# A change to a kernel

A Trainium2 kernel in Tile. Each change is traced through the code before it is run; then its result is given, and at the end why.

## The inputs

From the reference program:

~~~python
D_MODEL = 2048
BATCH = 1
SEQ = 128
DEPTH = 1
DEC_BATCH = 1
DEC_SEQ = 512
PAST_LEN = 128
GRID_W = 64
D_MIX = D_MODEL
D_A = D_MIX // 2
HEAD_A = 64
N_HEADS_A = D_A // HEAD_A
D_B = D_MIX - D_A
N_GROUPS_B = 8
HEAD_B = D_B // N_GROUPS_B
CHUNK = 128
DECAY_LORA = 64
A_LORA = 64
GATE_LORA = 160
C_SHIFT = 3 * D_A + DECAY_LORA + A_LORA + GATE_LORA
P_IN = C_SHIFT + 2 * D_B
D_FF = -(-8 * D_MODEL // (3 * 256)) * 256
RMS_EPS = 1e-6
GN_EPS = HEAD_A * 1e-5
LN_EPS = 1e-5
F32 = jnp.float32
kernel_name = 'hymba_rwkv7_gmlp_flow_step'
_drawn_inputs = setup_inputs
def setup_inputs(seed: int = 0) -> dict:
    key = jax.random.key(seed)
    ks = jax.random.split(key, 32)
    nrm = lambda k, shape, s: jax.random.normal(k, shape, F32) * s
    L = DEPTH
    return {
        'x_prompt': nrm(ks[0], (BATCH, SEQ, D_MODEL), 1.0),
        'x_sample': nrm(ks[1], (DEC_BATCH, DEC_SEQ, D_MODEL), 1.0),
        'state_rwkv': nrm(ks[2], (DEC_BATCH, DEPTH, 2, N_HEADS_A, HEAD_A, HEAD_A), 1.0),
        'c': nrm(ks[3], (DEC_BATCH, D_MODEL), 1.0),
        'c_ctx': nrm(ks[4], (D_MODEL,), 1.0),
        'w_mod': nrm(ks[5], (L, D_MODEL, 6 * D_MODEL), 0.5 * D_MODEL ** -0.5),
        'b_mod': nrm(ks[6], (L, 6 * D_MODEL), 0.02),
        'norm1_g': 1.0 + nrm(ks[7], (L, D_MODEL), 0.05),
        'w_in': nrm(ks[8], (L, D_MODEL, P_IN), D_MODEL ** -0.5),
        'mu_shift': jax.random.uniform(ks[9], (L, 4, C_SHIFT), F32, 0.0, 0.5),
        'w0': jax.random.uniform(ks[10], (L, 2, D_A), F32, -4.0, 1.0),
        'w2': nrm(ks[11], (L, 2, DECAY_LORA, D_A), 0.5 * DECAY_LORA ** -0.5),
        'a0': nrm(ks[12], (L, 2, D_A), 0.5),
        'a2': nrm(ks[13], (L, 2, A_LORA, D_A), 0.5 * A_LORA ** -0.5),
        'g2': nrm(ks[14], (L, GATE_LORA, D_A), GATE_LORA ** -0.5),
        'k_k': 0.85 + nrm(ks[15], (L, D_A), 0.05),
        'k_a': 1.0 + nrm(ks[16], (L, D_A), 0.05),
        'r_k': nrm(ks[17], (L, N_HEADS_A, HEAD_A), 0.1),
        'gn_w': 1.0 + nrm(ks[18], (L, N_HEADS_A, HEAD_A), 0.05),
        'gn_b': nrm(ks[19], (L, N_HEADS_A, HEAD_A), 0.02),
        'gmlp_ln_g': 1.0 + nrm(ks[20], (L, N_GROUPS_B, HEAD_B), 0.05),
        'gmlp_ln_b': nrm(ks[21], (L, N_GROUPS_B, HEAD_B), 0.02),
        'w_spatial': nrm(ks[22], (L, N_GROUPS_B, CHUNK, CHUNK), CHUNK ** -0.5),
        'b_spatial': 1.0 + nrm(ks[23], (L, N_GROUPS_B, CHUNK), 0.05),
        'w_out': nrm(ks[24], (L, D_MIX, D_MODEL), D_MIX ** -0.5),
        'norm2_g': 1.0 + nrm(ks[25], (L, D_MODEL), 0.05),
        'w_ffn_gate': nrm(ks[26], (L, D_MODEL, D_FF), D_MODEL ** -0.5),
        'w_ffn_up': nrm(ks[27], (L, D_MODEL, D_FF), D_MODEL ** -0.5),
        'w_ffn_down': nrm(ks[28], (L, D_FF, D_MODEL), D_FF ** -0.5),
        'final_norm_g': 1.0 + nrm(ks[29], (D_MODEL,), 0.05),
    }
def setup_inputs(seed=0):
    import zlib
    import numpy as np
    out = dict(_drawn_inputs(seed))
    spreads = {}
    factors = {'gn_w': 7.082,
     'gn_b': 21.765,
     'gmlp_ln_g': 7.976,
     'gmlp_ln_b': 31.368,
     'b_spatial': 7.773,
     'norm2_g': 4.023}
    for name, (base, spread) in spreads.items():
        noise = np.random.default_rng([zlib.crc32(name.encode()), seed]).standard_normal(out[name].shape)
        drawn = base * np.exp(spread * noise) if base else spread * noise
        out[name] = __import__('jax').numpy.asarray(drawn.astype(out[name].dtype))
    for name, factor in factors.items():
        out[name] = (out[name] * factor).astype(out[name].dtype)
    return out
~~~

## The kernel

This version passes the check below. Parts that the changes do not touch are left out, as marked.

~~~python
import math
from contextlib import ExitStack
import concourse.bass as bass
import concourse.tile as tile
from concourse import mybir
from concourse.masks import make_identity
from concourse._compat import with_exitstack
F32 = mybir.dt.float32
F32R = mybir.dt.float32r
BF16 = mybir.dt.bfloat16
AF = mybir.ActivationFunctionType
ALU = mybir.AluOpType
AX = mybir.AxisListType
PSUM = bass.MemoryType.PSUM
DRAM = bass.MemoryType.DRAM
P = 128
D = 2048
KB = D // P
T = 640
NT = T // P
HALF = T // 2
CH = 64
NCH = T // CH
SEG = ((0, 256, 0), (256, 384, 1), (384, 640, 0))
LATC = [0, 1, 2, 3, 6, 7, 8, 9]
CTXC = [4, 5]
DA = 1024
NPAIR = DA // P
CSH = 3360
DFF = 5632
NFF = DFF // P
RMS_EPS = 1e-6
GN_EPS = 64 * 1e-5
LN_EPS = 1e-5
KAP = math.exp(-0.5)
GC0 = math.sqrt(2.0 / math.pi)
GC1 = 0.044715
C_MU = 0
# ... lines 39 to 42 left out
C_KK = 140
C_KA = 148
C_RK = 156
C_GW = 164
C_GB = 172
C_N1 = 180
C_N2 = 196
NPRM = 212
@with_exitstack
def flow_step(ctx: ExitStack, tc, x_prompt, x_sample, state_rwkv, c, c_ctx, w_mod, b_mod,
              norm1_g, w_in, mu_shift, w0, w2, a0, a2, g2, k_k, k_a, r_k, gn_w, gn_b,
              gmlp_ln_g, gmlp_ln_b, w_spatial, b_spatial, w_out, norm2_g, w_ffn_gate,
              w_ffn_up, w_ffn_down, final_norm_g, y_prompt, y_sample, new_state, dbg=None):
    nc = tc.nc
    V, S, G, TE = nc.vector, nc.scalar, nc.gpsimd, nc.tensor
    dbg = dbg or {}
    def dump(name, ap):
        if name in dbg:
            nc.sync.dma_start(dbg[name], ap)
    def xrows(t):
        return x_prompt[0] if t == 2 else x_sample[0, (t - t // 3) * P:(t - t // 3 + 1) * P, :]
    def yrows(t):
        return y_prompt[0] if t == 2 else y_sample[0, (t - t // 3) * P:(t - t // 3 + 1) * P, :]
    cp = ctx.enter_context(tc.tile_pool(name="const", bufs=1))
    dp = ctx.enter_context(tc.tile_pool(name="dram", bufs=1, space=DRAM))
    ident = cp.tile([P, P], F32, name="ident")
    make_identity(nc, ident)
    I2 = cp.tile([P, CH], F32, name="I2")
    for h in range(2):
        s = slice(CH * h, CH * h + CH)
        V.tensor_copy(I2[s, :], ident[s, s])
    scan1 = cp.tile([P, T], BF16, name="scan1")
    V.memset(scan1, 1.0)
    mask = cp.tile([P, P], F32, name="mask")
    V.tensor_tensor_scan(out=mask[:, CH:P], data0=scan1[:, :CH], data1=I2, initial=0.0,
                         op0=ALU.mult, op1=ALU.add)
    V.tensor_sub(mask[:, 0:CH], mask[:, CH:P], I2)
    V.memset(scan1.rearrange("p (c t) -> p c t", t=CH)[:, :, 0:1], 0.0)
    bones = cp.tile([P, P], F32, name="bones")
# ... lines 82 to 84 left out
    mhalf = cp.tile([P, 1], F32, name="mhalf")
    G.memset(mhalf, -0.5)
    def rsqrt(out, in_):
        G.tensor_tensor(out=out, in0=in_, in1=mhalf.to_broadcast(list(in_.shape)), op=ALU.pow)
    prm = cp.tile([P, NPRM], F32, name="prm")
    wa = cp.tile([P, T], F32, name="wa")
    gs1 = cp.tile([P, T], F32, name="gs1")
    mix = cp.tile([P, 1024], F32, name="mix")
    gs2 = mix[96:128, 0:T]
    modc = {g: cp.tile([P, KB, 2], F32, name=f"modc{g}") for g in (3, 4)}
    cT = cp.tile([P, KB, 2], F32, name="cT")
    d_mod = dp.tile([6, 2, D], F32, name="d_mod")
    d_o = dp.tile([KB, P, T], F32, name="d_o")
    d_x1 = dp.tile([T, D], F32, name="d_x1")
    d_rkv = dp.tile([3, NPAIR, P, T], F32, name="d_rkv")
    d_vt = dp.tile([NPAIR, 2, T, P], F32, name="d_vt")
    d_yr = dp.tile([NPAIR, T, P], F32, name="d_yr")
    c3 = lambda ap: ap.rearrange("(c t) v -> c t v", t=CH)
    d_y = dp.tile([NPAIR, 2, T, P], F32, name="d_y")
    d_p = dp.tile([KB, P, T], F32, name="d_p")
    st = ctx.enter_context(tc.tile_pool(name="st", bufs=3, side="right"))
    def split(src, nk):
        n = 512 // nk
        raw = st.tile([P, nk, n], F32, tag="raw", name="raw", bufs=2)
        nc.sync.dma_start(raw, src.rearrange("(k p) n -> p k n", p=P))
        hi = st.tile([P, nk, n], F32R, tag="hi", name="hi")
        lo = st.tile([P, nk, n], F32R, tag="lo", name="lo")
        S.copy(hi, raw)
        V.tensor_sub(lo, raw, hi.bitcast(F32))
        return hi, lo
    def stationary(w, col, xh, xl, pool):
        out = []
        for q in range(4):
            hi, lo = split(w[q * 512:(q + 1) * 512, col:col + P], 4)
            for hf in range(2):
                s = slice(HALF * hf, HALF * hf + HALF)
                if q == 0:
                    out.append(pool.tile([P, HALF], F32, tag="big", name="big"))
                ps = out[hf]
                for k in range(4):
                    kb = 4 * q + k
                    TE.matmul(ps, hi[:, k, :], xh[:, kb, s], start=(kb == 0), stop=False)
                    TE.matmul(ps, hi[:, k, :], xl[:, kb, s], start=False, stop=False)
                    TE.matmul(ps, lo[:, k, :], xh[:, kb, s], start=False, stop=(kb == KB - 1))
        return out
    def mod_group(wpool, spool, pspool, g):
        pm = pspool.tile([P, 512], F32, tag="pmod", name=f"pm{g}")
        bm = spool.tile([P, 512], F32, tag="bm", name="bm")
        for j in range(4):
            for v in range(2):
                nc.scalar.dma_start(bm[32 * j + v:32 * j + v + 1, :],
                                    b_mod[:, g * D + 512 * j:g * D + 512 * j + 512])
        for kb in range(KB):
            wt = wpool.tile([P, D], F32, tag="wmod", name="wt")
            nc.sync.dma_start(wt, w_mod[0, kb * P:(kb + 1) * P, g * D:(g + 1) * D])
            for j in range(4):
                TE.matmul(pm[32 * j:32 * j + 2, :], cT[:, kb, :], wt[:, 512 * j:512 * j + 512],
                          start=(kb == 0), stop=(kb == KB - 1), tile_position=(0, 32 * j))
        ms = spool.tile([P, 512], F32, tag="modsb", name=f"ms{g}")
        G.memset(ms, 0.0)
        for j in range(4):
            V.tensor_add(ms[32 * j:32 * j + 2, :], pm[32 * j:32 * j + 2, :], bm[32 * j:32 * j + 2, :])
        return ms
    def mod_cols(pspool, ms, out):
        pt = pspool.tile([P, 4, P], F32, tag="pt", name="ptm")
        for cb in range(4):
            TE.transpose(pt[:, cb, :], ms[:, cb * P:(cb + 1) * P], ident)
        src = pt.rearrange("p cb (j r) -> p j cb r", r=32)
        for v in range(2):
            V.tensor_copy(out.rearrange("p (j cb) v -> p j cb v", cb=4)[:, :, :, v],
                          src[:, :, :, v])
    def mod_rows(ms, g):
        for j in range(4):
            nc.sync.dma_start(d_mod[g, :, 512 * j:512 * j + 512], ms[32 * j:32 * j + 2, :])
    hp = ExitStack()
    hpool = hp.enter_context(tc.tile_pool(name="hpool", bufs=1))
    h_hi = hpool.tile([P, KB, T], F32R, name="h_hi")
    h_lo = hpool.tile([P, KB, T], F32R, name="h_lo")
    with ExitStack() as ph:
        wmp = ph.enter_context(tc.tile_pool(name="wmp", bufs=3))
        p0 = ph.enter_context(tc.tile_pool(name="p0", bufs=1))
        p0b = ph.enter_context(tc.tile_pool(name="p0b", bufs=2))
        ps0 = ph.enter_context(tc.tile_pool(name="ps0", bufs=2, space=PSUM))
        crow = p0.tile([32, P], F32, name="crow")
        nc.scalar.dma_start(crow[0:16, :], c.rearrange("o (r p) -> (o r) p", p=P))
        nc.scalar.dma_start(crow[16:32, :], c_ctx.rearrange("(r p) -> r p", p=P))
        th0 = p0.tile([32, P], F32, name="th0")
        S.activation(th0, crow, AF.Tanh, scale=0.5)
        V.tensor_scalar(th0, th0, 0.5, 0.5, op0=ALU.mult, op1=ALU.add)
        V.tensor_mul(crow, crow, th0)
        pc = ps0.tile([P, 4, P], F32, tag="pt", name="pc")
        TE.transpose(pc[:, 0, 0:32], crow, ident[0:32, 0:32])
        V.tensor_copy(cT[:, :, 0], pc[:, 0, 0:16])
        V.tensor_copy(cT[:, :, 1], pc[:, 0, 16:32])
        rowA = p0.tile([P, P], F32, name="rowA")
        rowB = p0.tile([P, P], F32, name="rowB")
# ... lines 181 to 183 left out
        for m in range(4):
# ... lines 185 to 188 left out
            nc.scalar.dma_start(rowA[C_MU3 + m:C_MU3 + m + 1, 0:32], mu_shift[0, m:m + 1, 3328:3360])
        for off, src in ((C_W0, w0[0].rearrange("d (r p) -> (d r) p", p=P)),
                         (C_A0, a0[0].rearrange("d (r p) -> (d r) p", p=P)),
                         (C_KK, k_k[0].rearrange("(r p) -> r p", p=P)),
# ... lines 193 to 197 left out
                         (C_N2, norm2_g[0].rearrange("(r p) -> r p", p=P))):
            nc.scalar.dma_start(rowB[off - nA:off - nA + src.shape[0], :], src)
        pp = ps0.tile([P, 4, P], F32, tag="pt", name="pp")
        TE.transpose(pp[:, 0, :], rowA, ident)
        TE.transpose(pp[:, 1, :], rowB, ident)
        V.tensor_copy(prm[:, 0:nA], pp[:, 0, 0:nA])
        V.tensor_copy(prm[:, nA:NPRM], pp[:, 1, 0:NPRM - nA])
        xnT = p0.tile([P, KB, T], F32, name="xnT")
        for t in range(NT):
            xt = p0b.tile([P, D], F32, name="xt")
            nc.scalar.dma_start(xt, xrows(t))
            junk = ps0.tile([P, D], F32, name="junk", bufs=1)
            ss = p0b.tile([P, 1], F32, name="ss")
            S.activation(junk, xt, AF.Square, accum_out=ss)
            V.tensor_scalar(ss, ss, 1.0 / D, RMS_EPS, op0=ALU.mult, op1=ALU.add)
            rs = p0b.tile([P, 1], F32, name="rs")
            rsqrt(rs, ss)
            V.tensor_scalar_mul(xt, xt, rs[:, 0:1])
            for q in range(4):
                pt = ps0.tile([P, 4, P], F32, tag="pt", name="ptx")
                for b in range(4):
                    TE.transpose(pt[:, b, :], xt[:, (4 * q + b) * P:(4 * q + b + 1) * P], ident)
                V.tensor_copy(xnT[:, 4 * q:4 * q + 4, t * P:(t + 1) * P], pt)
        mc = {}
        for g in (1, 0):
            ms = mod_group(wmp, p0b, ps0, g)
            mc[g] = p0.tile([P, KB, 2], F32, name=f"mc{g}")
            mod_cols(ps0, ms, mc[g])
        A1 = p0.tile([P, KB, 2], F32, name="A1")
        V.tensor_scalar_add(A1, mc[1], 1.0)
        V.tensor_tensor(out=A1, in0=A1,
                        in1=prm[:, C_N1:C_N1 + KB].unsqueeze(2).to_broadcast([P, KB, 2]), op=ALU.mult)
        for kb in range(KB):
            hf = p0b.tile([P, T], F32, name="hf")
# ... lines 232 to 237 left out
    RQ = nc.sync
    pbx = ExitStack()
    pb = pbx.enter_context(tc.tile_pool(name="pb", bufs=3, space=PSUM))
    bk = hp.enter_context(tc.tile_pool(name="bk", bufs=1))
    def in_block(col):
        return stationary(w_in[0], col, h_hi, h_lo, pb)
    c0l = bk.tile([P, 27], F32, name="c0l")
    c0c = bk.tile([P, 27], F32, name="c0c")
    def mucol(m, b):
        col = C_MU + 24 * m + b if b < 24 else (C_MU2 + 2 * m + b - 24 if b < 26 else C_MU3 + m)
        return prm[:, col:col + 1]
    for (dst, a, n) in ((slice(0, 24), C_MU, 24), (slice(24, 26), C_MU2, 2), (slice(26, 27), C_MU3, 1)):
        V.tensor_add(c0c[:, dst], prm[:, a:a + n], prm[:, a + n:a + 2 * n])
        V.tensor_add(c0l[:, dst], prm[:, a + 2 * n:a + 3 * n], prm[:, a + 3 * n:a + 4 * n])
    V.tensor_add(c0l, c0l, c0c)
    V.tensor_scalar(c0l, c0l, -1.0, 1.0, op0=ALU.mult, op1=ALU.add)
    V.tensor_scalar(c0c, c0c, -1.0, 1.0, op0=ALU.mult, op1=ALU.add)
    def shifted(halves, b, n=P):
        pr = bk.tile([P, T], F32, tag="praw", name="praw")[:n, :]
        dst = bk.tile([P, T], F32, tag="dst", name="dst")[:n, :]
        for (lo, hi, v) in ((0, 256, 0), (256, 320, 1), (320, 384, 1), (384, 640, 0)):
            hf = lo // HALF
            S.activation(dst[:, lo:hi], halves[hf][:n, lo - HALF * hf:hi - HALF * hf], AF.Copy,
                         scale=(c0c if v else c0l)[:n, b:b + 1])
        for hf in range(2):
            S.copy(pr[:, HALF * hf:HALF * hf + HALF], halves[hf][:n, :])
        def add(o, i, m):
            V.scalar_tensor_tensor(out=o, in0=i, scalar=mucol(m, b)[:n, :], in1=o,
                                   op0=ALU.mult, op1=ALU.add)
        d3, q3 = v3(dst), v3(pr)
        add(d3[:, :, 1:CH], q3[:, :, 0:CH - 1], 0)
        add(d3[:, :, 0:CH - 1], q3[:, :, 1:CH], 1)
        add(dst[:, 320:321], pr[:, 319:320], 0)
        add(dst[:, 319:320], pr[:, 320:321], 1)
        for (o, i, n_) in ((64, 0, 192), (384, 192, 64), (448, 384, 192)):
            add(dst[:, o:o + n_], pr[:, i:i + n_], 2)
            add(dst[:, i:i + n_], pr[:, o:o + n_], 3)
        return dst
    z = shifted(in_block(3072), 24)
    S.activation(wa[0:64, :], z[0:64, :], AF.Tanh)
# ... lines 278 to 280 left out
    V.tensor_scalar(gs1, gs1, 0.5, 0.5, op0=ALU.mult, op1=ALU.add)
    z = shifted(in_block(3328), 26, n=32)
    S.activation(gs2, z, AF.Tanh, scale=0.5)
    V.tensor_scalar(gs2, gs2, 0.5, 0.5, op0=ALU.mult, op1=ALU.add)
    w0h = bk.tile([P, 32], F32, name="w0h")
    V.tensor_scalar_mul(w0h, prm[:, C_W0:C_W0 + 32], 0.5)
    kah = bk.tile([P, 8], F32, name="kah")
    V.tensor_scalar_mul(kah, prm[:, C_KA:C_KA + 8], 0.5)
    ka1 = bk.tile([P, 8], F32, name="ka1")
    V.tensor_scalar(ka1, kah, -1.0, 1.0, op0=ALU.mult, op1=ALU.add)
    gb2 = bk.tile([P, 8], F32, name="gb2")
    V.tensor_scalar_mul(gb2, prm[:, C_GB:C_GB + 8], 2.0)
    def raw_block(j):
        hs = in_block(CSH + P * j)
        pr = bk.tile([P, T], F32, tag="praw", name="praw")
        for hf in range(2):
            S.copy(pr[:, HALF * hf:HALF * hf + HALF], hs[hf])
        nc.sync.dma_start(d_p[j], pr)
    with ExitStack() as ph:
        rw = ph.enter_context(tc.tile_pool(name="rw", bufs=1))
        sm = ph.enter_context(tc.tile_pool(name="sm", bufs=2))
        db = ph.enter_context(tc.tile_pool(name="db", bufs=2, space=DRAM))
        pg = ph.enter_context(tc.tile_pool(name="pg", bufs=2, space=PSUM))
        pq = ph.enter_context(tc.tile_pool(name="pq", bufs=2, space=PSUM))
        po = ph.enter_context(tc.tile_pool(name="po", bufs=1, space=PSUM))
        def bulk_pair(p):
            for i, col in ((0, P * p), (2, 2 * DA + P * p), (1, DA + P * p)):
                z = shifted(in_block(col), 8 * i + p)
                RQ.dma_start(d_rkv[i, p], z)
                if i == 2:
                    vt = bk.tile([P, NT, P], F32, tag="praw", name="vt")
                    for (t0, t1) in ((0, 4), (4, 5)):
                        ps = pb.tile([P, 4, P], F32, tag="big", name="pvt")
                        for t in range(t0, t1):
                            TE.transpose(ps[:, t - t0, :], z[:, t * P:(t + 1) * P], ident)
                        S.copy(vt[:, t0:t1, :], ps[:, 0:t1 - t0, :])
                    RQ.dma_start(d_vt[p, 0].rearrange("(q t) v -> t q v", t=P), vt)
                    RQ.dma_start(c3(d_vt[p, 1]), c3(d_vt[p, 0])[:, ::-1])
        def pmm(rhs_list, evac, pool=None):
            for hf in range(2):
                s = slice(HALF * hf, HALF * hf + HALF)
                ps = (pool or pg).tile([P, HALF], F32, tag="g", name="pmm")
                for i, (l, r) in enumerate(rhs_list):
                    TE.matmul(ps, l, r[:, s], start=(i == 0), stop=(i == len(rhs_list) - 1))
                evac(ps, s)
        class Pair:
            pass
        def pre(p):
            o = Pair()
            o.p = p
            o.r, o.k, o.v = (rw.tile([P, T], F32, tag=n, name=n) for n in ("rs", "ks", "vs"))
# ... lines 332 to 334 left out
            o.w = sm.tile([P, 2, P], F32, tag="wsl", name="wsl", bufs=1)
            RQ.dma_start(o.w[0:64, :, :], w2[0, :, :, p * P:(p + 1) * P].rearrange("d k n -> k d n"))
            RQ.dma_start(o.w[64:128, :, :], a2[0, :, :, p * P:(p + 1) * P].rearrange("d k n -> k d n"))
            kkr = rw.tile([P, T], F32, tag="nkk", name="kkr")
            V.tensor_scalar_mul(kkr, o.k, prm[:, C_KK + p:C_KK + p + 1])
            sq = rw.tile([P, T], F32, tag="t1", name="sqk")
            S.activation(sq, kkr, AF.Square)
            ssq = rw.tile([P, T], F32, tag="t2", name="ssq")
# ... lines 343 to 347 left out
            o.fs = rw.tile([P, T], F32, tag="fs", name="fs")
            return o
        def stage_a(o, d):
# ... lines 351 to 355 left out
            sg = rw.tile([P, T], F32, tag="t1", name="sg")
# ... lines 357 to 360 left out
            tha = rw.tile([P, T], F32, tag="t3", name="tha")
# ... lines 362 to 364 left out
            L = rw.tile([P, T], F32, tag="t2", name="L")
# ... lines 366 to 370 left out
            gam = rw.tile([P, T], F32, tag="t1", name="gam")
            S.activation(gam, L, AF.Exp, scale=-KAP)
            S.activation(L, L, AF.Exp, scale=KAP)
            u.gend = sm.tile([P, NCH], F32, tag="gend", name="gend")
            S.copy(u.gend, v3(gam)[:, :, last])
            u.R = R = rw.tile([P, NCH, 2, CH], F32, tag="R", name="R", bufs=2)
            X = rw.tile([P, NCH, 2, CH], F32, tag="X", name="X")
# ... lines 378 to 386 left out
            f = o.fs if d == 0 else rw.tile([P, T], F32, tag="t1", name="f")
# ... lines 388 to 397 left out
            u.G = Gm = rw.tile([P, NCH, 2, P], F32, tag="Gm", name="Gm", bufs=2)
            for (c0, c1) in ((0, 4), (4, 8), (8, NCH)):
                for h in range(2):
                    s = slice(64 * h, 64 * h + 64)
                    ps = pg.tile([P, 4, P], F32, tag="g", name="pG")
# ... lines 403 to 407 left out
            dd = db.tile([2, 4, NCH, 16, 16], F32, tag="dd", name="dd")
# ... lines 409 to 413 left out
            u.XT = XT = rw.tile([P, NCH, 2, CH], F32, tag="XT", name="XT", bufs=2)
            for (c0, c1) in ((0, 8), (8, NCH)):
                for h in range(2):
                    s = slice(64 * h, 64 * h + 64)
                    ps = pg.tile([P, 8, CH], F32, tag="g", name="pXT")
# ... lines 419 to 423 left out
        def stage_a2(u):
# ... lines 425 to 438 left out
            d2 = db.tile([2, 4, NCH, 2, 16, 16], F32, tag="d2", name="d2")
            RQ.dma_start(d2.rearrange("h q c w a b -> (h q c) w a b"), tt)
            TB = rw.tile([P, NCH, 2, 32], F32, tag="TB", name="TB")
            A1_ = rw.tile([P, NCH, 32], F32, tag="A1_", name="A1_")
            u.TF = TF = rw.tile([P, NCH, CH], F32, tag="TF", name="TF", bufs=2)
# ... lines 444 to 457 left out
            def blk(lhs, rhs):
                ps = pg.tile([P, NCH, 32], F32, tag="g", name="pblk")
                for cc in range(NCH):
                    for a_ in range(4):
                        s = slice(32 * a_, 32 * a_ + 32)
                        TE.matmul(ps[s, cc, :], lhs[s, cc, :], rhs[s, cc, :], start=True, stop=True,
                                  tile_position=(32 * a_, 32 * a_))
                return ps
            M1 = rw.tile([P, NCH, 32], F32, tag="M1", name="M1")
# ... lines 467 to 473 left out
            M2 = rw.tile([P, NCH, 32], F32, tag="M1", name="M2")
            ps = pg.tile([P, NCH, 32], F32, tag="g", name="pM2")
            for cc in range(NCH):
                for h in range(2):
                    TE.matmul(ps[hi32(h), cc, :], Gm[lo32(h), cc, h, 32:64], Tn[lo32(h), cc, :],
                              start=True, stop=True, tile_position=(64 * (1 - h), 64 * (1 - h) + 32))
            for h in range(2):
                S.copy(M2[hi32(h), :, :], ps[hi32(h), :, :])
            ps = pg.tile([P, NCH, 32], F32, tag="g", name="pT2")
            for cc in range(NCH):
                for h in range(2):
                    TE.matmul(ps[lo32(h), cc, :], M2[hi32(h), cc, :], TF[hi32(h), cc, 32:64],
                              start=True, stop=True, tile_position=(64 * (1 - h) + 32, 64 * (1 - h)))
            for h in range(2):
                S.copy(TF[lo32(h), :, 32:64], ps[lo32(h), :, :])
            return u
        def bonus(o):
            p = o.p
            V.scalar_tensor_tensor(out=o.fs, in0=o.fs, scalar=prm[:, C_RK + p:C_RK + p + 1], in1=o.r,
                                   op0=ALU.mult, op1=ALU.mult)
            o.bv = rw.tile([P, T], F32, tag="bv", name="bv")
            pmm([(bones, o.fs)], lambda ps, s: V.tensor_mul(o.bv[:, s], ps, o.v[:, s]))
        def swap(src):
            ps = pq.tile([P, CH], F32, tag="q", name="psw")
            for h in range(2):
                s = slice(64 * h, 64 * h + 64)
                TE.matmul(ps[s, :], src[s, :], I2[s, :], start=True, stop=True)
            o = sm.tile([P, CH], F32, tag="ST", name="ST", bufs=6)
            V.tensor_copy(o, ps)
            return o
        def stage_b(u):
            o, d = u.o, u.d
            p, R, Gm, XT, TF = o.p, u.R, u.G, u.XT, u.TF
            Z = rw.tile([P, NCH, 2, CH], F32, tag="Z", name="Z")
# ... lines 508 to 511 left out
            s0 = sm.tile([P, CH], F32, tag="s0", name="s0")
            RQ.dma_start(s0, state_rwkv[0, 0, d, 2 * p:2 * p + 2].rearrange("h v k -> (h v) k"))
            Y = rw.tile([P, NCH, CH], F32, tag="Y", name="Y")
            seqs = [LATC[::-1], CTXC[::-1]] if d else [LATC, CTXC]
            cur = [swap(s0), None]
            for step in range(len(LATC)):
                for which in range(2):
# ... lines 519 to 521 left out
                    ST = cur[which]
                    w_ps = pq.tile([P, CH], F32, tag="q", name="w_ps")
                    for h in range(2):
                        s = slice(64 * h, 64 * h + 64)
                        q = slice(64 * (1 - h), 64 * (1 - h) + 64)
                        if ST is not None:
                            TE.matmul(w_ps[q, :], R[s, cc, 0, :], ST[s, :], start=True, stop=False)
                        TE.matmul(w_ps[q, :], Gm[s, cc, h, 0:CH], Z[s, cc, h, :], start=ST is None, stop=True)
                    W = sm.tile([P, CH], F32, tag="W", name="W")
                    V.tensor_copy(W, w_ps)
                    u_ps = pq.tile([P, CH], F32, tag="q", name="u_ps")
                    for h in range(2):
                        q = slice(64 * (1 - h), 64 * (1 - h) + 64)
                        TE.matmul(u_ps[q, :], TF[q, cc, :], W[q, :], start=True, stop=True)
                    V.tensor_copy(Z[0:64, cc, 1, :], u_ps[0:64, :])
                    S.copy(Z[64:128, cc, 0, :], u_ps[64:128, :])
                    s_ps = pq.tile([P, CH], F32, tag="q", name="s_ps")
                    for h in range(2):
                        s = slice(64 * h, 64 * h + 64)
                        TE.matmul(s_ps[s, :], XT[:, cc, h, :], Z[:, cc, h, :], start=True, stop=True)
                    ge = u.gend[:, cc:cc + 1]
                    if step + 1 < len(seqs[which]) or which == 1:
                        SN = sm.tile([P, CH], F32, tag="ST", name="SN", bufs=6)
                        if ST is None:
                            V.tensor_scalar_mul(SN, s_ps, ge)
                        else:
                            SG = sm.tile([P, CH], F32, tag="SG", name="SG", bufs=3)
                            S.activation(SG, ST, AF.Copy, scale=ge)
                            V.scalar_tensor_tensor(out=SN, in0=s_ps, scalar=ge, in1=SG,
                                                   op0=ALU.mult, op1=ALU.add)
                        cur[which] = SN
                    y_ps = pq.tile([P, CH], F32, tag="q", name="y_ps")
                    for h in range(2):
                        s = slice(64 * h, 64 * h + 64)
                        if ST is not None:
                            TE.matmul(y_ps[s, :], R[s, cc, 1, :], ST[s, :], start=True, stop=False)
                        TE.matmul(y_ps[s, :], Gm[:, cc, h, CH:P], Z[:, cc, h, :], start=ST is None, stop=True)
                    S.copy(Y[:, cc, :], y_ps)
            fin = swap(cur[1])
            RQ.dma_start(new_state[0, 0, d, 2 * p:2 * p + 2].rearrange("h v k -> (h v) k"), fin)
            bc = lambda ap: ap.unsqueeze(2).to_broadcast([P, NCH, CH])
            mn = sm.tile([P, NCH], F32, tag="mn", name="mn")
# ... lines 564 to 566 left out
            sq = rw.tile([P, NCH, CH], F32, tag="tb", name="sq")
            S.activation(sq, Y, AF.Square)
            vr_ = sm.tile([P, NCH], F32, tag="mn", name="vr_")
            V.tensor_reduce(out=vr_, in_=sq, axis=AX.X, op=ALU.add)
            V.tensor_scalar(vr_, vr_, 1.0 / CH, GN_EPS, op0=ALU.mult, op1=ALU.add)
            rstd = sm.tile([P, NCH], F32, tag="rstd", name="rstd")
            rsqrt(rstd, vr_)
            V.tensor_tensor(out=Y, in0=Y, in1=bc(rstd), op=ALU.mult)
            dst = d_y[p, d].rearrange("(c t) v -> t c v", t=CH)
            for h in range(2):
                s = slice(64 * h, 64 * h + 64)
                RQ.dma_start(dst[:, :, s], Y[s, :, :])
            if d:
                RQ.dma_start(c3(d_yr[p]), c3(d_y[p, 1])[:, ::-1])
        def post(u):
            o, d = u.o, u.d
            p = o.p
            yt = rw.tile([P, NT, P], F32, tag="tb", name="yt")
            RQ.dma_start(yt, (d_yr[p] if d else d_y[p, 0]).rearrange("(q t) v -> t q v", t=P))
            for (t0, t1) in ((0, 4), (4, 5)):
                ps = po.tile([P, 4, P], F32, tag="g", name="pO")
                for t in range(t0, t1):
                    TE.transpose(ps[:, t - t0, :], yt[:, t, :], ident)
                dst = o.bv[:, t0 * P:t1 * P].rearrange("p (t n) -> p t n", n=P)
                V.scalar_tensor_tensor(out=dst, in0=ps[:, 0:t1 - t0, :], scalar=prm[:, C_GW + p:C_GW + p + 1],
                                       in1=dst, op0=ALU.mult, op1=ALU.add)
            if d == 0:
                return
            g2a = sm.tile([P, P], F32, tag="g2a", name="g2a", bufs=1)
            g2b = sm.tile([P, P], F32, tag="g2b", name="g2b", bufs=1)[96:128, :]
            RQ.dma_start(g2a, g2[0, 0:P, p * P:(p + 1) * P])
            RQ.dma_start(g2b, g2[0, P:160, p * P:(p + 1) * P])
            pmm([(g2a, gs1), (g2b, gs2)],
                lambda ps, s: V.scalar_tensor_tensor(out=o.bv[:, s], in0=o.bv[:, s], scalar=gb2[:, p:p + 1],
                                                     in1=ps, op0=ALU.add, op1=ALU.mult), po)
# ... lines 602 to 604 left out
        units = {}
        def start(i):
            p, d = divmod(i, 2)
            o = pre(p) if d == 0 else units[i - 1].o
            units[i] = stage_a(o, d)
            if d == 1:
                bonus(o)
# ... lines 612 to 621 left out
    oap = oax.enter_context(tc.tile_pool(name="oap", bufs=1, side="right"))
    o_hi = [None] * KB
    o_lo = [None] * KB
    def o_split(pool, spool, kb, src=None):
        if src is None:
            src = spool.tile([P, T], F32, tag="of", name="of")
            nc.sync.dma_start(src, d_o[kb])
        o_hi[kb] = pool.tile([P, T], F32R, tag=f"oh{kb}", name=f"oh{kb}")
        o_lo[kb] = pool.tile([P, T], F32R, tag=f"ol{kb}", name=f"ol{kb}")
        S.copy(o_hi[kb], src)
        V.tensor_sub(o_lo[kb], src, o_hi[kb].bitcast(F32))
    with ExitStack() as ph:
        gp = ph.enter_context(tc.tile_pool(name="gp", bufs=1))
        gs = ph.enter_context(tc.tile_pool(name="gs", bufs=2))
        wmp = ph.enter_context(tc.tile_pool(name="wmp2", bufs=2))
        pt_ = ph.enter_context(tc.tile_pool(name="pt_", bufs=2, space=PSUM))
        pm_ = ph.enter_context(tc.tile_pool(name="pm_", bufs=1, space=PSUM))
        def gelu2(j, tag):
            xx = gp.tile([P, T], F32, tag=tag, name=tag)
            nc.sync.dma_start(xx, d_p[j])
            sq = gp.tile([P, T], F32, tag="gq", name="gq")
            S.activation(sq, xx, AF.Square)
            V.tensor_scalar(sq, sq, GC1, 1.0, op0=ALU.mult, op1=ALU.add)
            V.tensor_mul(sq, sq, xx)
            S.activation(sq, sq, AF.Tanh, scale=GC0)
            V.scalar_tensor_tensor(out=xx, in0=sq, scalar=1.0, in1=xx, op0=ALU.add, op1=ALU.mult)
            return xx
        def gmlp(g):
            lng = gs.tile([P, P], F32, name="lng")
            lnb = gs.tile([P, P], F32, name="lnb")
            bsp = gs.tile([P, P], F32, name="bsp")
            nc.sync.dma_start(lng, gmlp_ln_g[0, g].partition_broadcast(P))
            nc.sync.dma_start(lnb, gmlp_ln_b[0, g].partition_broadcast(P))
            nc.sync.dma_start(bsp, b_spatial[0, g].partition_broadcast(P))
            wsp = gs.tile([P, P], F32, name="wsp")
            nc.sync.dma_start(wsp, w_spatial[0, g])
            pw = pt_.tile([P, 4, P], F32, tag="pt", name="pw")
            TE.transpose(pw[:, 0, :], wsp, ident)
            wspT = gs.tile([P, P], F32, name="wspT")
            S.copy(wspT, pw[:, 0, :])
            vv = gelu2(8 + g, "gx")
            vt = gp.tile([P, NT, P], F32, name="vt2")
            for (t0, t1) in ((0, 4), (4, 5)):
                ps = pt_.tile([P, 4, P], F32, tag="pt", name="pvt2")
                for t in range(t0, t1):
                    TE.transpose(ps[:, t - t0, :], vv[:, t * P:(t + 1) * P], ident)
                S.copy(vt[:, t0:t1, :], ps[:, 0:t1 - t0, :])
            bc = lambda ap: ap.unsqueeze(2).to_broadcast([P, NT, P])
            mn = gs.tile([P, NT], F32, name="gmn")
            V.tensor_reduce(out=mn, in_=vt, axis=AX.X, op=ALU.add)
            V.tensor_scalar_mul(mn, mn, 1.0 / P)
            V.tensor_tensor(out=vt, in0=vt, in1=bc(mn), op=ALU.subtract)
            sq = gp.tile([P, NT, P], F32, tag="gq", name="gsq")
            S.activation(sq, vt, AF.Square)
            va = gs.tile([P, NT], F32, name="gva")
            V.tensor_reduce(out=va, in_=sq, axis=AX.X, op=ALU.add)
            V.tensor_scalar(va, va, 1.0 / P, 4.0 * LN_EPS, op0=ALU.mult, op1=ALU.add)
            rstd = gs.tile([P, NT], F32, name="grs")
            rsqrt(rstd, va)
            V.tensor_tensor(out=vt, in0=vt, in1=bc(rstd), op=ALU.mult)
            fb = lambda ap: ap.unsqueeze(1).to_broadcast([P, NT, P])
            V.tensor_tensor(out=vt, in0=vt, in1=fb(lng), op=ALU.mult)
            V.tensor_tensor(out=vt, in0=vt, in1=fb(lnb), op=ALU.add)
            uu = gelu2(g, "gu")
            sp = gp.tile([P, NT, P], F32, tag="gx", name="sp")
            for (t0, t1) in ((0, 4), (4, 5)):
                ps = pt_.tile([P, 4, P], F32, tag="pt", name="psp")
                for t in range(t0, t1):
                    TE.matmul(ps[:, t - t0, :], vt[:, t, :], wspT, start=True, stop=True)
                V.tensor_tensor(out=sp[:, t0:t1, :], in0=ps[:, 0:t1 - t0, :],
                                in1=bsp.unsqueeze(1).to_broadcast([P, t1 - t0, P]), op=ALU.add)
            V.scalar_tensor_tensor(out=uu, in0=uu, scalar=0.5, in1=sp.rearrange("p t n -> p (t n)"),
                                   op0=ALU.mult, op1=ALU.mult)
            nc.sync.dma_start(d_o[8 + g], uu)
            dump(f"o{8 + g}", uu)
        mg = [2, 4, 3, 5]
        for g in range(8):
            raw_block(8 + g)
            raw_block(g)
            if g % 2 == 1:
                mgi = mg[g // 2]
                ms = mod_group(wmp, gp, pm_, mgi)
                if mgi in (2, 5):
                    mod_rows(ms, mgi)
                else:
                    mod_cols(pt_, ms, modc[mgi])
# ... lines 708 to 711 left out
    accp = ctx.enter_context(tc.tile_pool(name="accp", bufs=1))
    acc = accp.tile([P, NT, D], F32, name="acc")
    ssp = accp.tile([P, NT, 4], F32, name="ssp")
    with ExitStack() as ph:
        obp = ph.enter_context(tc.tile_pool(name="obp", bufs=1))
        o2p = ph.enter_context(tc.tile_pool(name="o2p", bufs=2))
        ps3 = ph.enter_context(tc.tile_pool(name="ps3", bufs=6, space=PSUM))
        for kb in range(8, KB):
            o_split(obp, o2p, kb)
        for n in range(4):
            cs = slice(n * 512, n * 512 + 512)
            g1b = [o2p.tile([P, 512], F32, name=f"g1b{v}") for v in range(2)]
            for v in range(2):
                nc.sync.dma_start(g1b[v], d_mod[2, v, cs].partition_broadcast(P))
            pss = [ps3.tile([P, 512], F32, tag="a", name="pso") for t in range(NT)]
            for kb in range(KB):
                wh, wl = split(w_out[0, kb * P:(kb + 1) * P, cs], 1)
                for t in range(NT):
                    ts_ = slice(t * P, (t + 1) * P)
                    TE.matmul(pss[t], o_hi[kb][:, ts_], wh[:, 0, :], start=(kb == 0), stop=False)
                    TE.matmul(pss[t], o_lo[kb][:, ts_], wh[:, 0, :], start=False, stop=False)
                    TE.matmul(pss[t], o_hi[kb][:, ts_], wl[:, 0, :], start=False, stop=(kb == KB - 1))
            for t in range(NT):
                xt = o2p.tile([P, 512], F32, name="xt2")
                nc.sync.dma_start(xt, xrows(t)[:, cs])
                x1 = acc[:, t, cs]
                V.tensor_mul(x1, pss[t], g1b[1 if t == 2 else 0])
                V.tensor_add(x1, x1, xt)
                nc.sync.dma_start(d_x1[t * P:(t + 1) * P, cs], x1)
                S.activation(xt, x1, AF.Square, accum_out=ssp[:, t, n:n + 1])
    oax.close()
    with ExitStack() as ph:
        hp2 = ph.enter_context(tc.tile_pool(name="hp2", bufs=1))
        h2h = hp2.tile([P, KB, T], F32R, name="h2h")
        h2l = hp2.tile([P, KB, T], F32R, name="h2l")
        with ExitStack() as ph2:
            np_ = ph2.enter_context(tc.tile_pool(name="np", bufs=2))
            ps4 = ph2.enter_context(tc.tile_pool(name="ps4", bufs=4, space=PSUM))
            A2 = np_.tile([P, KB, 2], F32, name="A2", bufs=1)
            V.tensor_scalar_add(A2, modc[4], 1.0)
            V.tensor_tensor(out=A2, in0=A2,
                            in1=prm[:, C_N2:C_N2 + KB].unsqueeze(2).to_broadcast([P, KB, 2]), op=ALU.mult)
            for t in range(NT):
                v = 1 if t == 2 else 0
                ss = np_.tile([P, 1], F32, name="ss2")
                V.tensor_reduce(out=ss, in_=ssp[:, t, :], axis=AX.X, op=ALU.add)
                V.tensor_scalar(ss, ss, 1.0 / D, RMS_EPS, op0=ALU.mult, op1=ALU.add)
                rs = np_.tile([P, 1], F32, name="rs2")
                rsqrt(rs, ss)
                V.tensor_scalar_mul(acc[:, t, :], acc[:, t, :], rs[:, 0:1])
                for q in range(4):
                    pt = ps4.tile([P, 4, P], F32, tag="pt4", name="pt4")
                    for b in range(4):
                        TE.transpose(pt[:, b, :], acc[:, t, (4 * q + b) * P:(4 * q + b + 1) * P], ident)
                    hf = np_.tile([P, 4, P], F32, name="hf2")
# ... lines 767 to 773 left out
        ap_ = ph.enter_context(tc.tile_pool(name="actp", bufs=2))
        ps5 = ph.enter_context(tc.tile_pool(name="ps5", bufs=3, space=PSUM))
        ps6 = ph.enter_context(tc.tile_pool(name="ps6", bufs=5, space=PSUM))
        FB = 4
        for fc in range(NFF // FB):
            ahs, als = [], []
            for fb in range(FB):
                f = fc * FB + fb
                gg = stationary(w_ffn_gate[0], f * P, h2h, h2l, ps5)
                sg = ap_.tile([P, T], F32, tag="sg5", name="sg5")
# ... lines 784 to 786 left out
                ah = ap_.tile([P, T], F32R, tag="ah", name="ah", bufs=FB + 1)
                al = ap_.tile([P, T], F32R, tag="al", name="al", bufs=FB + 1)
# ... lines 789 to 795 left out
            for n in range(4):
                cs = slice(n * 512, n * 512 + 512)
                pss = [ps6.tile([P, 512], F32, tag="d", name="psd") for t in range(NT)]
# ... lines 799 to 812 left out
    with ExitStack() as ph:
        ep = ph.enter_context(tc.tile_pool(name="ep", bufs=2))
        fg = ep.tile([P, D], F32, name="fg", bufs=1)
        nc.sync.dma_start(fg, final_norm_g.partition_broadcast(P))
        g2t = [ep.tile([P, D], F32, name=f"g2t{v}", bufs=1) for v in range(2)]
        for v in range(2):
            nc.sync.dma_start(g2t[v], d_mod[5, v].partition_broadcast(P))
        for t in range(NT):
            x1 = ep.tile([P, D], F32, name="x1e")
            nc.sync.dma_start(x1, d_x1[t * P:(t + 1) * P, :])
            x2 = ep.tile([P, D], F32, name="x2")
            V.tensor_mul(x2, acc[:, t, :], g2t[1 if t == 2 else 0])
            V.tensor_add(x2, x2, x1)
            ss = ep.tile([P, 1], F32, name="sse")
            S.activation(x1, x2, AF.Square, accum_out=ss)
            V.tensor_scalar(ss, ss, 1.0 / D, RMS_EPS, op0=ALU.mult, op1=ALU.add)
            rs = ep.tile([P, 1], F32, name="rse")
# ... lines 830 to 832 left out
_INS = ['x_prompt', 'x_sample', 'state_rwkv', 'c', 'c_ctx', 'w_mod', 'b_mod', 'norm1_g', 'w_in', 'mu_shift',
        'w0', 'w2', 'a0', 'a2', 'g2', 'k_k', 'k_a', 'r_k', 'gn_w', 'gn_b', 'gmlp_ln_g', 'gmlp_ln_b', 'w_spatial',
        'b_spatial', 'w_out', 'norm2_g', 'w_ffn_gate', 'w_ffn_up', 'w_ffn_down', 'final_norm_g']
_OUTS = [((1, 128, 2048), 'float32'), ((1, 512, 2048), 'float32'), ((1, 1, 2, 16, 64, 64), 'float32')]
def kernel(**inputs):
# ... lines 838 to 844 left out
    for name in _INS:
        a = _np.ascontiguousarray(inputs[name])
        arrays[f"in_{name}_dram"] = a
        args.append(nc.dram_tensor(f"in_{name}_dram", a.shape, _mybir.dt.from_np(a.dtype), kind="ExternalInput").ap())
    for i, (shape, dtype) in enumerate(_OUTS):
        dt = _mybir.dt.from_np(_np.dtype(dtype))
        args.append(nc.dram_tensor(f"out_{i}_dram", shape, dt, kind="ExternalOutput").ap())
# ... lines 852 to 857 left out
~~~

## The check

Each version is built for the chip and then run in the instruction-level simulator with its race detector on. The run must end, and the outputs must be finite and agree with the reference within bounds. A version can fail by a data race, a semaphore race, a deadlock, NaN or inf, wrong values, a read of memory that it has not written, or a refusal by the build. The simulator fills memory that was never written with NaN and refuses most reads of bytes that still belong to an earlier tile. Tile gives a tile its slot at its first write; tiles of one tag take their slots in the order in which the code first writes them, while other ready work may be reordered; a deadlock over slots is found when the kernel is built. The race detector takes semaphore waits and drains, with what follows from them, as order. Queue order serves between TensorE's matmuls and transposes, except in the row-tile case below; on another engine it does not order a compute instruction's write after an earlier compute instruction's read, whatever the distance. It also counts as data races, when nothing orders them, two engines on one PSUM bank and 32-partition quadrant, reads included; two matmuls from different row tiles of one tiling mode into one bank and quadrant; and two Pool instructions in which different Q7 cores both read or both write the same 16 partitions, the cores being counted from each operand's start partition. A wait on an engine's compute instruction covers its earlier compute instructions. Most reads of SBUF or PSUM bytes last written under another tensor's name are refused, padding included.

## Change 1, to the kernel above

~~~diff
--- before.py
+++ after.py
@@ -92,7 +92,7 @@
     mix = cp.tile([P, 1024], F32, name="mix")
     gs2 = mix[96:128, 0:T]
     modc = {g: cp.tile([P, KB, 2], F32, name=f"modc{g}") for g in (3, 4)}
-    cT = cp.tile([P, KB, 2], F32, name="cT")
+    cT = cp.tile([P, 2 * KB + 32], F32, name="cT")
     d_mod = dp.tile([6, 2, D], F32, name="d_mod")
     d_o = dp.tile([KB, P, T], F32, name="d_o")
     d_x1 = dp.tile([T, D], F32, name="d_x1")
@@ -138,24 +138,38 @@
             wt = wpool.tile([P, D], F32, tag="wmod", name="wt")
             nc.sync.dma_start(wt, w_mod[0, kb * P:(kb + 1) * P, g * D:(g + 1) * D])
             for j in range(4):
-                TE.matmul(pm[32 * j:32 * j + 2, :], cT[:, kb, :], wt[:, 512 * j:512 * j + 512],
+                TE.matmul(pm[32 * j:32 * j + 2, :], cT[:, 2 * kb:2 * kb + 2], wt[:, 512 * j:512 * j + 512],
                           start=(kb == 0), stop=(kb == KB - 1), tile_position=(0, 32 * j))
         ms = spool.tile([P, 512], F32, tag="modsb", name=f"ms{g}")
         G.memset(ms, 0.0)
         for j in range(4):
             V.tensor_add(ms[32 * j:32 * j + 2, :], pm[32 * j:32 * j + 2, :], bm[32 * j:32 * j + 2, :])
         return ms
-    def mod_cols(pspool, ms, out):
-        pt = pspool.tile([P, 4, P], F32, tag="pt", name="ptm")
+    def mod_half(g, hh, mac, pool):
+        c0 = g * D + 1024 * hh
+        for j in range(4):
+            for v in range(2):
+                nc.sync.dma_start(mac[32 * j + v:32 * j + v + 1, :], b_mod[:, c0 + 256 * j:c0 + 256 * j + 256])
+        for kq in range(8):
+            pm = pool.tile([P, 256], F32, tag="big", name="pmk")
+            for j in range(4):
+                wt = st.tile([P, 2, 256], F32, tag="raw", name="wtk", bufs=2)
+                nc.sync.dma_start(wt, w_mod[0, kq * 256:(kq + 1) * 256, c0 + 256 * j:c0 + 256 * j + 256]
+                                  .rearrange("(k p) n -> p k n", p=P))
+                for k in range(2):
+                    kb = 2 * kq + k
+                    TE.matmul(pm[32 * j:32 * j + 32, :], cT[:, 2 * kb:2 * kb + 32], wt[:, k, :],
+                              start=(k == 0), stop=(k == 1), tile_position=(0, 32 * j))
+            V.tensor_add(mac, mac, pm)
+            yield
+    def mod_cols(pspool, ms, out, tag="pt"):
+        pt = pspool.tile([P, 4, P], F32, tag=tag, name="ptm")
         for cb in range(4):
             TE.transpose(pt[:, cb, :], ms[:, cb * P:(cb + 1) * P], ident)
         src = pt.rearrange("p cb (j r) -> p j cb r", r=32)
         for v in range(2):
             V.tensor_copy(out.rearrange("p (j cb) v -> p j cb v", cb=4)[:, :, :, v],
                           src[:, :, :, v])
-    def mod_rows(ms, g):
-        for j in range(4):
-            nc.sync.dma_start(d_mod[g, :, 512 * j:512 * j + 512], ms[32 * j:32 * j + 2, :])
     hp = ExitStack()
     hpool = hp.enter_context(tc.tile_pool(name="hpool", bufs=1))
     h_hi = hpool.tile([P, KB, T], F32R, name="h_hi")
@@ -174,8 +188,10 @@
         V.tensor_mul(crow, crow, th0)
         pc = ps0.tile([P, 4, P], F32, tag="pt", name="pc")
         TE.transpose(pc[:, 0, 0:32], crow, ident[0:32, 0:32])
-        V.tensor_copy(cT[:, :, 0], pc[:, 0, 0:16])
-        V.tensor_copy(cT[:, :, 1], pc[:, 0, 16:32])
+        G.memset(cT, 0.0)
+        cT3 = cT[:, 0:2 * KB].rearrange("p (k v) -> p k v", v=2)
+        V.tensor_copy(cT3[:, :, 0], pc[:, 0, 0:16])
+        V.tensor_copy(cT3[:, :, 1], pc[:, 0, 16:32])
         rowA = p0.tile([P, P], F32, name="rowA")
         rowB = p0.tile([P, P], F32, name="rowB")
         G.memset(rowB, 0.0)
@@ -290,6 +306,25 @@
     V.tensor_scalar(ka1, kah, -1.0, 1.0, op0=ALU.mult, op1=ALU.add)
     gb2 = bk.tile([P, 8], F32, name="gb2")
     V.tensor_scalar_mul(gb2, prm[:, C_GB:C_GB + 8], 2.0)
+    def mod_all():
+        for g in (2, 4, 3, 5):
+            for hh in range(2):
+                mac = bk.tile([P, 256], F32, tag="mac", name="mac")
+                G.memset(mac, 0.0)
+                yield from mod_half(g, hh, mac, pb)
+                if g in (2, 5):
+                    for j in range(4):
+                        c0 = 1024 * hh + 256 * j
+                        nc.sync.dma_start(d_mod[g, :, c0:c0 + 256], mac[32 * j:32 * j + 2, :])
+                else:
+                    pt = pb.tile([P, 2, P], F32, tag="big", name="ptk")
+                    for cb in range(2):
+                        TE.transpose(pt[:, cb, :], mac[:, cb * P:(cb + 1) * P], ident)
+                    src = pt.rearrange("p cb (j r) -> p j cb r", r=32)
+                    dst = modc[g][:, 8 * hh:8 * hh + 8, :].rearrange("p (j cb) v -> p j cb v", cb=2)
+                    for v in range(2):
+                        V.tensor_copy(dst[:, :, :, v], src[:, :, :, v])
+    mods = mod_all()
     def raw_block(j):
         hs = in_block(CSH + P * j)
         pr = bk.tile([P, T], F32, tag="praw", name="praw")
@@ -306,6 +341,7 @@
         def bulk_pair(p):
             for i, col in ((0, P * p), (2, 2 * DA + P * p), (1, DA + P * p)):
                 z = shifted(in_block(col), 8 * i + p)
+                next(mods, None)
                 RQ.dma_start(d_rkv[i, p], z)
                 if i == 2:
                     vt = bk.tile([P, NT, P], F32, tag="praw", name="vt")
@@ -498,7 +534,7 @@
             for h in range(2):
                 s = slice(64 * h, 64 * h + 64)
                 TE.matmul(ps[s, :], src[s, :], I2[s, :], start=True, stop=True)
-            o = sm.tile([P, CH], F32, tag="ST", name="ST", bufs=6)
+            o = sm.tile([P, CH], F32, tag="ST", name="ST", bufs=5)
             V.tensor_copy(o, ps)
             return o
         def stage_b(u):
@@ -509,7 +545,7 @@
             for h in range(2):
                 s = slice(64 * h, 64 * h + 64)
                 RQ.dma_start(Z[s, :, h, :], vsrc[:, :, s])
-            s0 = sm.tile([P, CH], F32, tag="s0", name="s0")
+            s0 = sm.tile([P, CH], F32, tag="s0", name="s0", bufs=1)
             RQ.dma_start(s0, state_rwkv[0, 0, d, 2 * p:2 * p + 2].rearrange("h v k -> (h v) k"))
             Y = rw.tile([P, NCH, CH], F32, tag="Y", name="Y")
             seqs = [LATC[::-1], CTXC[::-1]] if d else [LATC, CTXC]
@@ -541,11 +577,11 @@
                         TE.matmul(s_ps[s, :], XT[:, cc, h, :], Z[:, cc, h, :], start=True, stop=True)
                     ge = u.gend[:, cc:cc + 1]
                     if step + 1 < len(seqs[which]) or which == 1:
-                        SN = sm.tile([P, CH], F32, tag="ST", name="SN", bufs=6)
+                        SN = sm.tile([P, CH], F32, tag="ST", name="SN", bufs=5)
                         if ST is None:
                             V.tensor_scalar_mul(SN, s_ps, ge)
                         else:
-                            SG = sm.tile([P, CH], F32, tag="SG", name="SG", bufs=3)
+                            SG = sm.tile([P, CH], F32, tag="SG", name="SG", bufs=2)
                             S.activation(SG, ST, AF.Copy, scale=ge)
                             V.scalar_tensor_tensor(out=SN, in0=s_ps, scalar=ge, in1=SG,
                                                    op0=ALU.mult, op1=ALU.add)
@@ -593,7 +629,7 @@
             if d == 0:
                 return
             g2a = sm.tile([P, P], F32, tag="g2a", name="g2a", bufs=1)
-            g2b = sm.tile([P, P], F32, tag="g2b", name="g2b", bufs=1)[96:128, :]
+            g2b = mix[96:128, T:T + P]
             RQ.dma_start(g2a, g2[0, 0:P, p * P:(p + 1) * P])
             RQ.dma_start(g2b, g2[0, P:160, p * P:(p + 1) * P])
             pmm([(g2a, gs1), (g2b, gs2)],
@@ -633,9 +669,7 @@
     with ExitStack() as ph:
         gp = ph.enter_context(tc.tile_pool(name="gp", bufs=1))
         gs = ph.enter_context(tc.tile_pool(name="gs", bufs=2))
-        wmp = ph.enter_context(tc.tile_pool(name="wmp2", bufs=2))
         pt_ = ph.enter_context(tc.tile_pool(name="pt_", bufs=2, space=PSUM))
-        pm_ = ph.enter_context(tc.tile_pool(name="pm_", bufs=1, space=PSUM))
         def gelu2(j, tag):
             xx = gp.tile([P, T], F32, tag=tag, name=tag)
             nc.sync.dma_start(xx, d_p[j])
@@ -694,17 +728,11 @@
                                    op0=ALU.mult, op1=ALU.mult)
             nc.sync.dma_start(d_o[8 + g], uu)
             dump(f"o{8 + g}", uu)
-        mg = [2, 4, 3, 5]
         for g in range(8):
-            raw_block(8 + g)
-            raw_block(g)
-            if g % 2 == 1:
-                mgi = mg[g // 2]
-                ms = mod_group(wmp, gp, pm_, mgi)
-                if mgi in (2, 5):
-                    mod_rows(ms, mgi)
-                else:
-                    mod_cols(pt_, ms, modc[mgi])
+            for j in (8 + g, g):
+                raw_block(j)
+                for _ in range(3):
+                    next(mods, None)
             gmlp(g)
             o_split(oap, gs, g)
     hp.close()
~~~

### Trace

1. The hunks, in order.
 - `cT` changes from [P,16,2] to [P,64] F32 (128 to 256 bytes).
 - `mod_group` slices `cT[:, 2*kb:2*kb+2]`. New generator `mod_half` uses `pool` tag "big", `st` tag "raw" and `mac`. `mod_cols` gains a tag; `mod_rows` goes.
 - `G.memset(cT)` and view `cT3`.
 - New `mod_all`: `bk` tag "mac" [P,256], pb tag "big" `ptk`, `d_mod` and `modc`.
 - `bulk_pair` gains `next(mods, None)`.
 - ST bufs 6 to 5, s0 2 to 1, SG 3 to 2.
 - `g2b` becomes `mix[96:128, T:T+P]`.
 - Pools wmp2 and pm_ go; the gmlp loop calls `next(mods, None)` six times per g.

2. `cT` contents. `G.memset(cT, 0.0)` covers columns 0..63. The two copies then write 2k and 2k+1 for k=0..15, which is columns 0..31. The widest read is kb=15: columns 30..61, inside 64 and all written. For kb=0 the slice is 0..31, for kb=7 it is 14..45. Its first two columns are always chunk kb's c and c_ctx, so output rows 32j and 32j+1 are right; rows 32j+2..32j+31 get finite leftovers. Pool memset followed by Vector copies is a write after write on one tile, which Tile tracks.

3. `mod_half` matmuls. `pm` is [P,256] F32, 1024 bytes, one bank. Each j writes partitions 32j..32j+31 with K=128 and M=32 at `tile_position=(0, 32 * j)`. The moving operand `wt[:, k, :]` has 256 columns. start is at k=0 and stop at k=1. Does start for j=1 clear j=0's bits? The Trainium skill's PSUM page makes the zero region bank times the 32-partition quadrants written, so each j clears only its own quadrant. All four tiles share the full row span, so no two row tiles meet. After j=3 every partition of `pm` is written, so `V.tensor_add(mac, mac, pm)` reads nothing unwritten, and it has one PSUM input.

4. Weight indices. For kq, rows kq*256..+255 split as (k p), so chunk kb=2kq+k: kq=0 gives 0,1; kq=3 gives 6,7; kq=7 gives 14,15. Columns are c0+256j. wt is [P,2,256], 2048 bytes, the same as `raw` at [P,nk,512/nk], fully written by its DMA.

5. `mac`. Memset to zero, then eight row DMAs of `b_mod[:, ...]` with shape [1,256] into rows 32j+v, then eight adds. Memset and DMA overlap and are ordered through the tile. The bias enters once per half. The next half's memset has to follow the DMAs or transposes reading the old `mac` (bufs=1), and those precede it in the code, so no cycle arises.

6. Outputs. Row form: `d_mod[g, :, c0:c0+256]` with c0=1024hh+256j is [2,256] from `mac[32j:32j+2]`. For hh=1, j=3 that is 1792..2047; the eight pieces tile 0..2047. Column form: `pt[p, cb, 32j+v]` equals mac[32j+v, 128cb+p], the mod column 1024hh+256j+128cb+p, hence block 8hh+2j+cb. The destination `modc[g][:, 8*hh:8*hh+8, :]` split as (j cb) with cb=2 gives the same index, shape [P,4,2] on both sides. The transposes read all 128 rows of `mac`, finite by steps 2 and 3.

7. Does the generator finish? There are 4 groups x 2 halves x 8 = 64 yields, so the tail of group 5 needs the 65th `next`. `bulk_pair` gives 3 per pair; its callers are in left-out lines, but `d_rkv` must be filled for all eight pairs, so 24. gmlp gives 8 x 2 x 3 = 48. The total is 72, above 65. After 24 calls the state is g=4, hh=0 with eight adds done; its transposes come at the 25th, during the gmlp loop. `bk` is open there since `hp.close()` follows the loop, and pb is in use by `raw_block`. The first reader of the group-2 rows, `d_mod[2, v, cs]`, is after the loop.

8. PSUM slots of "big", bufs=3. In `bulk_pair`, `shifted` has read both halves before `next(mods, None)` writes pmk; pmk is read by the add before the yield, and ptk by the two copies. No "big" tile is held across a yield. Likewise each wtk is read by its two matmuls at once. Every release therefore lies earlier in the code than the write needing it. Banks in that phase: 3+2+2+1=8, unchanged.

9. ST with five slots, where one is held long. Number the ST tiles of a unit: 0 swap(s0); 1 and 2 step 0; 3 and 4 step 1; 5..9 are which=0 in steps 2..6; 10 is `fin`. Left-out lines 519-521 hold the skip for short sequences, with CTXC having two chunks. Tile 4 stays live until `fin = swap(cur[1])`. Would tile 9 wait for tile 4's slot? Under strict rotation by five it would, and swap(cur[1]) comes later, a cycle. But Tile takes a slot from the free pool at the first write, not the one five back. When tile 9 is written, tile 4 and tile 8 are needed; 5, 6 and 7 have all readers earlier in the code. Three live against five slots closes it.

10. s0 and SG. s0 is read by `swap(s0)` only, and the next unit's load waits for that. SG is written by Scalar and read by the very next Vector instruction; two slots suffice.

11. `g2b` in `mix`. `gs2` is columns 0..639 of partitions 96..127; `g2b` is 640..767 of 1024, disjoint. The DMA writes [32,128] from rows 128..159 of g2, then `pmm` reads it with `gs2`, both on partitions 96..127 as before, under the name mix. The next pair's DMA is a write after read on a tracked tile. Other uses of `mix` sit in left-out lines; the printed `(h q c)` workspace layout is 2*4*10=80 partitions, below 96, but whether it lives in `mix` is not shown.

12. Space in the pair phase: added mac 1024 and cT 128 = 1152. Freed: ST 256, s0 256, SG 256, g2b 512 = 1280. Net 128 bytes less. The gmlp phase loses two 8192-byte wmod slots, bm and modsb.

13. Space in the first phase, +128 bytes. h_hi+h_lo 81920, xnT 40960, wmod 24576, xt 16384, bm+modsb 8192, hf 5120, crow+th0+rowA+rowB 2048, mc+A1 384, ss+rs 128, st 16384 give 196096. Constants: 512+256+1280+512+512+32+864+2560+2560+4096+256+256 = 13696. Total 209792 against about 212,800, so about 3,000 bytes spare. Another double-buffered [P,T] F32 tile in the left-out lines would already have overflowed before, so 128 more fits short of an exact edge.

14. Removed names: `mod_rows`, `wmp2` and `pm_` have no printed user left. `mod_group` remains for g=1,0, with its pools `wmp`, `p0b` and `ps0`.

15. Weighing. No certain fault appears. The riskiest new access is `g2b` in `mix`, closed by `gs2 = mix[96:128, 0:T]` stopping at 640, subject to unseen uses; next is the ST count, closed by the free-pool slot rule. The forecast is a pass.

Verdict before the run: it passes the check (chance of passing: 85 in 100).

### Result

The version passed the check.

## Why change 1 passed

A near version was refused by the build:

~~~text
ValueError: Not enough space for pool "sm" with 5.625 kb per partition, max_allocated=0 in MemoryType.SB. There was 3.5 kb per partition left
  Pool allocated at kernel.py:329
  line 874, in kernel: flow_step(tc, *args)
~~~

From that version to this one (the hunks that bear on the fault; one other is left out):

~~~diff
--- before.py
+++ after.py
@@ -146,18 +146,19 @@
             V.tensor_add(ms[32 * j:32 * j + 2, :], pm[32 * j:32 * j + 2, :], bm[32 * j:32 * j + 2, :])
         return ms
-    def mod_steps(g, mac, pool):
-        for kb in range(KB):
-            pm = pool.tile([P, 512], F32, tag="big", name="pmk")
+    def mod_half(g, hh, mac, pool):
+        c0 = g * D + 1024 * hh
+        for j in range(4):
+            for v in range(2):
+                nc.sync.dma_start(mac[32 * j + v:32 * j + v + 1, :], b_mod[:, c0 + 256 * j:c0 + 256 * j + 256])
+        for kq in range(8):
+            pm = pool.tile([P, 256], F32, tag="big", name="pmk")
             for j in range(4):
-                wt = st.tile([P, 512], F32, tag="raw", name="wtk", bufs=2)
-                nc.sync.dma_start(wt, w_mod[0, kb * P:(kb + 1) * P, g * D + 512 * j:g * D + 512 * j + 512])
-                TE.matmul(pm[32 * j:32 * j + 32, :], cT[:, 2 * kb:2 * kb + 32], wt, start=True, stop=True,
-                          tile_position=(0, 32 * j))
-            if kb == 0:
-                bm = mac
-                for j in range(4):
-                    for v in range(2):
-                        nc.sync.dma_start(bm[32 * j + v:32 * j + v + 1, :],
-                                          b_mod[:, g * D + 512 * j:g * D + 512 * j + 512])
+                wt = st.tile([P, 2, 256], F32, tag="raw", name="wtk", bufs=2)
+                nc.sync.dma_start(wt, w_mod[0, kq * 256:(kq + 1) * 256, c0 + 256 * j:c0 + 256 * j + 256]
+                                  .rearrange("(k p) n -> p k n", p=P))
+                for k in range(2):
+                    kb = 2 * kq + k
+                    TE.matmul(pm[32 * j:32 * j + 32, :], cT[:, 2 * kb:2 * kb + 32], wt[:, k, :],
+                              start=(k == 0), stop=(k == 1), tile_position=(0, 32 * j))
             V.tensor_add(mac, mac, pm)
             yield
@@ -311,11 +309,20 @@
     def mod_all():
         for g in (2, 4, 3, 5):
-            mac = bk.tile([P, 512], F32, tag="mac", name="mac")
-            G.memset(mac, 0.0)
-            yield from mod_steps(g, mac, pb)
-            if g in (2, 5):
-                mod_rows(mac, g)
-            else:
-                mod_cols(pb, mac, modc[g], "big")
+            for hh in range(2):
+                mac = bk.tile([P, 256], F32, tag="mac", name="mac")
+                G.memset(mac, 0.0)
+                yield from mod_half(g, hh, mac, pb)
+                if g in (2, 5):
+                    for j in range(4):
+                        c0 = 1024 * hh + 256 * j
+                        nc.sync.dma_start(d_mod[g, :, c0:c0 + 256], mac[32 * j:32 * j + 2, :])
+                else:
+                    pt = pb.tile([P, 2, P], F32, tag="big", name="ptk")
+                    for cb in range(2):
+                        TE.transpose(pt[:, cb, :], mac[:, cb * P:(cb + 1) * P], ident)
+                    src = pt.rearrange("p cb (j r) -> p j cb r", r=32)
+                    dst = modc[g][:, 8 * hh:8 * hh + 8, :].rearrange("p (j cb) v -> p j cb v", cb=2)
+                    for v in range(2):
+                        V.tensor_copy(dst[:, :, :, v], src[:, :, :, v])
     mods = mod_all()
     def raw_block(j):
@@ -528,5 +535,5 @@
                 s = slice(64 * h, 64 * h + 64)
                 TE.matmul(ps[s, :], src[s, :], I2[s, :], start=True, stop=True)
-            o = sm.tile([P, CH], F32, tag="ST", name="ST", bufs=6)
+            o = sm.tile([P, CH], F32, tag="ST", name="ST", bufs=5)
             V.tensor_copy(o, ps)
             return o
@@ -539,5 +546,5 @@
                 s = slice(64 * h, 64 * h + 64)
                 RQ.dma_start(Z[s, :, h, :], vsrc[:, :, s])
-            s0 = sm.tile([P, CH], F32, tag="s0", name="s0")
+            s0 = sm.tile([P, CH], F32, tag="s0", name="s0", bufs=1)
             RQ.dma_start(s0, state_rwkv[0, 0, d, 2 * p:2 * p + 2].rearrange("h v k -> (h v) k"))
             Y = rw.tile([P, NCH, CH], F32, tag="Y", name="Y")
@@ -571,9 +578,9 @@
                     ge = u.gend[:, cc:cc + 1]
                     if step + 1 < len(seqs[which]) or which == 1:
-                        SN = sm.tile([P, CH], F32, tag="ST", name="SN", bufs=6)
+                        SN = sm.tile([P, CH], F32, tag="ST", name="SN", bufs=5)
                         if ST is None:
                             V.tensor_scalar_mul(SN, s_ps, ge)
                         else:
-                            SG = sm.tile([P, CH], F32, tag="SG", name="SG", bufs=3)
+                            SG = sm.tile([P, CH], F32, tag="SG", name="SG", bufs=2)
                             S.activation(SG, ST, AF.Copy, scale=ge)
                             V.scalar_tensor_tensor(out=SN, in0=s_ps, scalar=ge, in1=SG,
@@ -623,5 +630,5 @@
                 return
             g2a = sm.tile([P, P], F32, tag="g2a", name="g2a", bufs=1)
-            g2b = sm.tile([P, P], F32, tag="g2b", name="g2b", bufs=1)[96:128, :]
+            g2b = mix[96:128, T:T + P]
             RQ.dma_start(g2a, g2[0, 0:P, p * P:(p + 1) * P])
             RQ.dma_start(g2b, g2[0, P:160, p * P:(p + 1) * P])
~~~

The tightest place is the SBUF space left when pool "sm" opens. The builder needs 5.625 kb (5760 bytes) and finds 3.5 kb (3584), so the near version is 2176 bytes short. The printed "sm" tiles give 5376 bytes. The three small statistics tags account for the other 384 if each of their six slots pads to 64 bytes.

The differing lines recover 2304 bytes. `mac = bk.tile([P, 256], F32, tag="mac", name="mac")` takes 1024 instead of 2048. One ST slot, one s0 slot and one SG slot save 256 each, and `g2b = mix[96:128, T:T + P]` saves 512. "sm" then needs 4480 of 4608 bytes, 128 spare. Keeping any single one of these five at its old size would exceed the space, by count, not run.

The halved accumulator stays right because `c0 = g * D + 1024 * hh` and `modc[g][:, 8 * hh:8 * hh + 8, :]` place each half. ST survives five slots because few tiles are live together, and `g2b` starts at column 640 where `gs2` stops. The deciding rule, that a pool must fit in what is left per partition, comes from the message.

On a chip. No chip run of this version is shown, and a pass in the simulator leaves that open.

The trace in hindsight. The forecast was right. Step 12 decided it: 1152 bytes added and 1280 freed, 128 fewer than the kernel before. The message agrees: without the wide `mac` and the 128-byte growth of `cT`, that kernel had 5760 bytes for a 5760-byte "sm". Step 12 gave only the difference, not how full the phase was. The pass settles the doubt about five ST slots in step 9, the unseen uses of `mix` in step 11, and the total with left-out tiles in step 13; steps 7, 11 and 13 leaned on left-out lines.

To carry over. When work moves into a phase whose SBUF is nearly full, add the new tiles and the freed slots in bytes for that phase, and check that each reduced slot count still covers the tiles live at once.
